# A change to a kernel

A Trainium2 kernel in raw Bass. Each change is traced through the code before it is run; then its result is given, and at the end why.

## The inputs

From the reference program:

~~~python
D_MODEL = 1024
BATCH = 1
SEQ = 1024
DEPTH = 1
DEC_BATCH = 8
DEC_SEQ = 8
PAST_LEN = 8192
PAGE_SIZE = 128
H_A = 4
DK_A = 128
DV_A = 256
W_A_QK = H_A * DK_A
W_A_V = H_A * DV_A
H_B = 8
DK_B = 128
DV_B = 128
W_B_QK = H_B * DK_B
W_B_V = H_B * DV_B
CONV_W = 4
C_CONV = 2 * W_B_QK + W_B_V
D_FF = 4 * D_MODEL
PLE_DIM = 256
MLSTM_CHUNK = 64
GDN_CHUNK = 64
EPS = 1e-6
F_BIAS_LO = 3.0
F_BIAS_HI = 6.0
IN_SIZES = (W_A_QK, W_A_QK, W_A_V, H_A, H_A, W_A_V, C_CONV, H_B, H_B, W_B_V, D_MODEL, D_MODEL)
N_IN = sum(IN_SIZES)
kernel_name = 'hybrid_mlstm_gdn_decode_step'
_drawn_inputs = setup_inputs
def setup_inputs(seed: int = 0) -> dict:
    key = jax.random.key(seed)
    ks = jax.random.split(key, 32)
    f32 = jnp.float32
    def nrm(k, shape, s):
        return (s * jax.random.normal(k, shape, dtype=f32)).astype(f32)
    dt = jnp.exp(jax.random.uniform(ks[16], (DEPTH, H_B), minval=math.log(1e-3), maxval=math.log(1e-1), dtype=f32))
    return {
        'x_prompt': nrm(ks[0], (BATCH, SEQ, D_MODEL), 1.0),
        'x_sample': nrm(ks[1], (DEC_BATCH, DEC_SEQ, D_MODEL), 1.0),
        'p_prompt': nrm(ks[2], (DEPTH, BATCH, SEQ, PLE_DIM), 1.0),
        'p_sample': nrm(ks[3], (DEPTH, DEC_BATCH, DEC_SEQ, PLE_DIM), 1.0),
        'state_mlstm_C': nrm(ks[4], (DEPTH, DEC_BATCH, H_A, DK_A, DV_A), 0.5),
        'state_mlstm_n': nrm(ks[5], (DEPTH, DEC_BATCH, H_A, DK_A), 0.5),
        'state_mlstm_m': 1.0 + nrm(ks[6], (DEPTH, DEC_BATCH, H_A), 0.5),
        'state_gdn_S': nrm(ks[7], (DEPTH, DEC_BATCH, H_B, DK_B, DV_B), 0.3),
        'state_gdn_conv': nrm(ks[8], (DEPTH, DEC_BATCH, CONV_W - 1, C_CONV), 1.0),
        'g_mix': 1.0 + nrm(ks[9], (DEPTH, D_MODEL), 0.05),
        'w_in': nrm(ks[10], (DEPTH, D_MODEL, N_IN), D_MODEL ** -0.5),
        'b_igate': nrm(ks[11], (DEPTH, H_A), 0.1),
        'b_fgate': jnp.linspace(F_BIAS_LO, F_BIAS_HI, H_A, dtype=f32)[None, :] + nrm(ks[12], (DEPTH, H_A), 0.1),
        'g_norm_a': 1.0 + nrm(ks[13], (DEPTH, W_A_V), 0.05),
        'conv_w': nrm(ks[14], (DEPTH, CONV_W, C_CONV), CONV_W ** -0.5),
        'a_log': jnp.log(jax.random.uniform(ks[15], (DEPTH, H_B), minval=1.0, maxval=16.0, dtype=f32)),
        'dt_bias': dt + jnp.log(-jnp.expm1(-dt)),
        'g_norm_b': 1.0 + nrm(ks[17], (DEPTH, DV_B), 0.05),
        'w_pa': nrm(ks[18], (DEPTH, W_A_V, D_MODEL), W_A_V ** -0.5),
        'w_pb': nrm(ks[19], (DEPTH, W_B_V, D_MODEL), W_B_V ** -0.5),
        'w_out': nrm(ks[20], (DEPTH, D_MODEL, D_MODEL), D_MODEL ** -0.5),
        'g_ffn': 1.0 + nrm(ks[21], (DEPTH, D_MODEL), 0.05),
        'w_up': nrm(ks[22], (DEPTH, D_MODEL, D_FF), D_MODEL ** -0.5),
        'w_down': nrm(ks[23], (DEPTH, D_FF, D_MODEL), D_FF ** -0.5),
        'g_ple': 1.0 + nrm(ks[24], (DEPTH, D_MODEL), 0.05),
        'w_pg': nrm(ks[25], (DEPTH, D_MODEL, D_MODEL), D_MODEL ** -0.5),
        'w_pp': nrm(ks[26], (DEPTH, PLE_DIM, D_MODEL), PLE_DIM ** -0.5),
        'g_final': 1.0 + nrm(ks[27], (D_MODEL,), 0.05),
    }
def setup_inputs(seed=0):
    import zlib
    import numpy as np
    out = dict(_drawn_inputs(seed))
    spreads = {}
    factors = {'g_norm_a': 3.872, 'g_norm_b': 3.759, 'g_ple': 30.338}
    for name, (base, spread) in spreads.items():
        noise = np.random.default_rng([zlib.crc32(name.encode()), seed]).standard_normal(out[name].shape)
        drawn = base * np.exp(spread * noise) if base else spread * noise
        out[name] = __import__('jax').numpy.asarray(drawn.astype(out[name].dtype))
    for name, factor in factors.items():
        out[name] = (out[name] * factor).astype(out[name].dtype)
    return out
~~~

## The kernel

This version passes the check below. Parts that the changes do not touch are left out, as marked.

~~~python
from contextlib import ExitStack
from math import log
import concourse.bass as bass
from concourse import mybir
F32 = mybir.dt.float32
F32R = mybir.dt.float32r
ALU = mybir.AluOpType
ACT = mybir.ActivationFunctionType
AX_X = mybir.AxisListType.X
P = 128
D = 1024
KT = D // P
SEQ = 1024
NB, NS = 8, 8
T = SEQ + NB * NS
L = 128
NC = SEQ // L
NCH = NC + 1
TP = NCH * L
# ... lines 20 to 22 left out
H_B, DV_B = 8, 128
# ... lines 24 to 39 left out
    def __init__(self, sem, per=1):
        self.sem, self.per = sem, per
# ... lines 42 to 46 left out
def wait(eng, ev, turn, n):
    eng.wait_ge(ev.sem, ev.at(turn, n))
class Chain:
    def __init__(self, eng, sem, per=0):
        self.eng, self.sem, self.per, self.turn, self.n = eng, sem, per, 0, 0
# ... lines 52 to 59 left out
class Banks:
    def __init__(self, tensors, slots, sem, name):
        self.tensors, self.slots = tensors, {s: i for i, s in enumerate(slots)}
        nb = len(tensors)
        self.uses = [len(range(b, len(slots), nb)) for b in range(nb)]
        self.full = [sem(f"{name}_full{b}") for b in range(nb)]
        self.took = [sem(f"{name}_taken{b}") for b in range(nb)]
    def _at(self, turn, slot):
        i = self.slots[slot]
        b = i % len(self.tensors)
        return b, turn * self.uses[b] + i // len(self.tensors)
    def tile(self, slot):
        return self.tensors[self.slots[slot] % len(self.tensors)]
    def claim(self, pe, turn, slot, *needs):
# ... lines 74 to 78 left out
        for nb, m in counts.items():
            m = turn * self.uses[nb] + m
            if not isinstance(m, int) or m > 0:
                pe.wait_ge(self.took[nb], m)
        return self.tensors[b]
    def filled(self, ins, slot):
        ins.then_inc(self.full[self.slots[slot] % len(self.tensors)], 1)
# ... lines 86 to 92 left out
    def release(self, ins, slot):
        ins.then_inc(self.took[self.slots[slot] % len(self.tensors)], 1)
# ... lines 95 to 106 left out
class Weights:
    def __init__(self, sb, sem, name, per, raw_slots=1, skip=0, split=None):
# ... lines 109 to 118 left out
    def load(self, eng, h, j, src, kt=KT):
        n = self.count(h, j)
        if not (isinstance(n, int) and n < self.rs):
# ... lines 122 to 125 left out
    def split_hi(self, dve, h, j, banks, kt=KT, after=None):
# ... lines 127 to 133 left out
        elif not (isinstance(n, int) and n < 2):
            banks.read(dve, h - 1, ("dense", j - 2 + self.per, NG - 1))
        dve.tensor_copy(self.hi[j % 2][:, 0:kt, :], self.raw[j % self.rs][:, 0:kt, :]).then_inc(self.hi_done, 1)
    def split_lo(self, pool, h, j, kt=KT):
        n = self.count(h, j)
        pool.wait_ge(self.hi_done, n + 1)
        pool.tensor_tensor(self.lo[j % 2][:, 0:kt, :], self.raw[j % self.rs][:, 0:kt, :],
                           self.hi[j % 2][:, 0:kt, :], ALU.subtract).then_inc(self.lo_done, 1)
    def ready(self, pe, h, j):
        n = self.count(h, j) + 1
        if not isinstance(n, int) or n > 0:
# ... lines 145 to 164 left out
def build(nc, x_prompt, x_sample, p_prompt, p_sample, state_C, state_n, state_m, state_S, state_conv, g_mix, w_in,
# ... lines 166 to 168 left out
    ctx = ExitStack()
# ... lines 170 to 178 left out
    def event(name, per=1):
        return Event(sem(name), per)
# ... lines 181 to 184 left out
    def sbuf_in(stack):
        return lambda name, shape, dt=F32: stack.enter_context(nc.sbuf_tensor(name, shape, dt))
    XT = scratch("XT", (KT, P, T))
    ROWS_A = scratch("ROWS_A", (H_A, 2, TP))
    DECS_A = scratch("DECS_A", (H_A, 16))
    ROWS_B = scratch("ROWS_B", (3, H_B, TP))
# ... lines 191 to 193 left out
    with ctx:
        ctx.enter_context(nc.allow_non_contiguous_dma(reason="small vectors, loaded once"))
        keep = sbuf_in(ctx)
        psum = [ctx.enter_context(nc.psum_tensor(f"bank{b}", [P, 512], F32)) for b in range(8)]
        ident = keep("ident", [P, P])
        ones = keep("ones", [P, P])
# ... lines 200 to 203 left out
        with ExitStack() as alias:
            hraw = sbuf_in(alias)("hraw", [P, 2 * KT * T])
        hs = ctx.enter_context(ExitStack())
        hbuf = sbuf_in(hs)
        hhi = hbuf("hhi", [P, KT, T], F32R)
        hlo = hbuf("hlo", [P, KT, T], F32R)
        gts = hs.enter_context(ExitStack())
        gbuf = sbuf_in(gts)
# ... lines 212 to 217 left out
        with ExitStack() as alias:
            gwbuf = sbuf_in(alias)
            GWH = gwbuf("gw_hi", [P, KT, P], F32R)
            GWL = gwbuf("gw_lo", [P, KT, P], F32R)
        CARRIED = 3 * TP + 4 * KT * P
        with ExitStack() as alias:
# ... lines 224 to 229 stand in the diff
        def prologue():
            with ExitStack() as st:
                sb = sbuf_in(st)
                sb("gw_room", [P, 2 * KT * P])
                xrow = sb("xrow", [P, NCH, D])
                xT = sb("xT", [P, KT, T])
                sq = [sb(f"sq{i}", [P, D]) for i in range(3)]
# ... lines 237 to 262 left out
                with nc.Block() as block:
# ... lines 264 to 280 left out
                    def _(pool):
                        pool.memset(ones[:], 1.0).then_inc(s_const, 1)
# ... lines 283 to 298 left out
                        pool.affine_select(out=ohb[:], in_=ones[:, 0:NB], compare_op=ALU.is_ge, fill=0.0, base=0,
# ... lines 300 to 347 left out
                    def _(act):
                        def copy(o, i):
                            return act.activation(o, i, ACT.Copy)
                        def square(c):
# ... lines 352 to 356 left out
                            act.activation(sq[c % 3][0:w, :], xrow[0:w, c, :], ACT.Square).then_inc(s_sq, 1)
# ... lines 358 to 394 left out
                    def _(dve):
                        def reduce(c):
                            w = rows(c)
                            dve.wait_ge(s_sq, c + 1)
                            dve.tensor_reduce(ssq[0:w, c:c + 1], sq[c % 3][0:w, :], AX_X, ALU.add).then_inc(s_ss, 1)
# ... lines 400 to 408 left out
                        def low(g, k):
# ... lines 410 to 412 left out
                            dve.scalar_tensor_tensor(hlo[:, k, a:a + w], psum[n % 6][:, 0:w], gm[:, k:k + 1],
                                                     hhi[:, k, a:a + w], ALU.mult, ALU.subtract).then_inc(s_hlo, 1)
# ... lines 415 to 433 left out
                        dve.tensor_tensor(GWL[:], gwr[:], GWH[:], ALU.subtract).then_inc(s_gl, 1)
# ... lines 435 to 439 left out
        def gates(sb):
# ... lines 441 to 459 left out
            R = [sb(f"g_r{i}", [P, TP]) for i in range(4)]
# ... lines 461 to 465 left out
            s_e, s_rows, s_t, s_tc = sem("gate_exponents"), sem("gate_stored"), sem("gate_turned"), sem("gate_copied")
# ... lines 467 to 477 left out
            class gate:
# ... lines 479 to 546 left out
                def softplus(act):
# ... lines 548 to 554 left out
                    act.activation(A[:], A[:], ACT.Ln, bias=ones[:, 0:1]).then_inc(s_act, 1)
# ... lines 556 to 584 left out
                def cumulate(dve):
# ... lines 586 to 594 left out
                    dve.memset(R[2][RF:RF + 32, T:TP], 1.0)
# ... lines 596 to 608 left out
                def exponents(dve):
# ... lines 610 to 622 left out
                    dve.tensor_tensor(R[3][f, 0:T], CUM[f, :], M[f, :], ALU.subtract).then_inc(s_e, 1)
                    dve.tensor_tensor(R[0][f, 0:T], IR[f, :], CUM[f, :], ALU.subtract).then_inc(s_e, 1)
                    dve.tensor_tensor(CD[f, :], CLAST[f, :], MLAST[f, :], ALU.subtract).then_inc(s_dve, 1)
# ... lines 626 to 630 left out
                    dve.tensor_tensor(prompt(R[1], RA), over_tokens(CLAST[a, 0:NC], L), prompt(CUM, RA), ALU.subtract)
                    dve.tensor_tensor(sample(R[1], RA), over_tokens(CLAST[a, NC:16], NS), sample(CUM, RA),
                                      ALU.subtract).then_inc(s_e, 1)
# ... lines 634 to 650 left out
        def delta():
            OFFS = (O_QKV + H_B * DK, O_QKV, O_QKV + 2 * H_B * DK, O_Z)
            TAP = (1, 0, 2)
            K_, Q_, V_, Z_, AK_, AQ_, AV_ = range(7)
            NEXT = {AK_: (H_B - 1, 4), AQ_: (H_B, 1), AV_: (H_B, 2)}
            S8, NB8 = 8, P // 8
            LOW = 3
            def dense(j):
                return [("dense", j, g) for g in range(NG)]
            def normed(j):
                return [("n", j, g) for g in range(NG)]
# ... lines 662 to 668 stand in the diff
                else:
                    slots += dense(Z_)[:1] + thirds("e0") + dense(Z_)[1:] + thirds("kt", "p2", "vt")
# ... lines 671 to 677 stand in the diff
            early = dense(Q_) + dense(V_) + dense(Z_)[:2] + normed(Q_) + thirds("p1") + dense(Z_)[2:] + dense(K_)[:2]
            early += [("rep", 0), ("rep", 1)] + dense(K_)[2:] + thirds("e0", "kt", "p2", "vt")
            early += order(True)[order(True).index(("z", LOW, 0)):]
            FB = Banks(psum[0:3], dense(K_), sem, "b_first")
            KB0 = Banks(psum[6:8], normed(K_), sem, "b_first_norm")
# ... lines 683 to 686 left out
            def ring(h):
                if isinstance(h, int) and h in (-2, -1, 0, H_B - 1):
# ... lines 689 to 698 left out
            with ExitStack() as st:
                sb = sbuf_in(st)
                sb("b_carried", [P, CARRIED])
                KN, QN, VS = CK, CQ, CV0
# ... lines 703 to 707 left out
                SM = sb("b_sm", [P, LEVELS - LOW, P])
# ... lines 709 to 711 left out
                gb, gbh = sb("b_gb", [P, 1]), sb("b_gbh", [P, 1])
                with ExitStack() as gst:
                    gate = gates(sbuf_in(gst))
                ZS = sb("b_z", [P, T])
# ... lines 716 to 722 stand in the diff
                REP8, AR = DM[:, 0:NCH * S8 * S8], DM[:, NCH * S8 * S8:2 * NCH * S8 * S8]
                GL = sb("b_gl", [P, 16])
                G8 = sb("b_g8", [P, NCH * S8])
                X8 = sb("b_x8", [P, NCH, S8])
                PR = sb("b_pr", [P, NCH, S8])
                S = [sb(f"b_s{i}", [P, P]) for i in range(2)]
                U = [sb(f"b_u{i}", [P, P]) for i in range(2)]
# ... lines 730 to 732 left out
                MASKS = 4 + 4 * (LEVELS - LOW)
# ... lines 734 to 738 left out
                s_hb = landed("b_out_stored")
                taps, hgs = event("b_taps_ready"), event("b_hg_ready")
                halos = event("b_halo_ready", 3)
                tap0 = event("b_tap0", 3)
# ... lines 743 to 748 stand in the diff
                gl = event("b_gl_ready")
                dx, dt = event("b_exponents", 3), event("b_decays", 3)
                diag, base, e0 = event("b_at_diagonal", 6), event("b_base", 3), event("b_e0")
                subst = event("b_substituted", 1 + 2 * (S8 - 1))
                masked = event("b_masked_ready")
                um, sgl = event("b_um_ready"), event("b_ss_decayed")
                osum, half = event("b_o_sums", 2), event("b_gb_halved")
                onorm, oscaled = event("b_o_norms", 2), event("b_o_scaled")
# ... lines 757 to 764 left out
                with nc.Block() as block:
                    @block.sync
                    def _(sp):
                        def slab(h, j, pos, head):
                            WS.load(sp, h, pos, win[:, bass.ds(head * P + OFFS[j], P)])
                        def row(h, i):
                            sp.dma_start((GAM, EG, KB)[i][:], ROWS_B[i, bass.ds(h, 1), :].to_broadcast([P, TP])).then_inc(s_row[i].sem, 16)
# ... lines 772 to 785 left out
                        def turn(h, scan, nxt):
                            if nxt:
# ... lines 788 to 790 left out
                                read(sp, h, ("p1", 2))
# ... lines 792 to 811 left out
                            if nxt:
                                slab(h + 1, V_, 2, h + 1)
# ... lines 814 to 822 left out
                        slab(0, V_, 2, 0)
# ... lines 824 to 832 left out
                        read(sp, 0, ("p1", 2))
# ... lines 834 to 838 left out
                        slab(1, V_, 2, 1)
# ... lines 840 to 848 left out
                    def _(pool):
# ... lines 850 to 853 left out
                        for x in (KN, QN, VS):
                            pool.memset(x[:, T:TP], 0.0).then_inc(s_mask, 1)
                        for l in range(LOW, LEVELS):
                            pool.memset(SM[:, l - LOW, :], 0.0).then_inc(s_mask, 1)
                        pool.affine_select(out=off[:], in_=ones[:], compare_op=ALU.not_equal, fill=0.0, base=0,
                                           pattern=[[-1, P]], channel_multiplier=1).then_inc(s_mask, 1)
                        n = 4 + LEVELS - LOW
                        pool.wait_ge(s_mask, n)
                        for l in range(LOW, LEVELS):
                            s = 1 << l
                            m = SM[:, l - LOW, :]
# ... lines 865 to 877 left out
                        def unit_lower(h):
                            for t in range(3):
                                v = three(third(AT, t))
                                taken(pool, h, ("p1", t))
# ... lines 882 to 891 stand in the diff
                            wait(pool, s_row[1], h, 1)
                            if scan:
                                SB.taken(pool, h - 1, ("o", NC))
# ... lines 895 to 905 stand in the diff
                        unit_lower(0)
                        turn(0, False, True)
                        with pool.Fori(1, H_B - 1) as h:
                            turn(h, True, True)
                        turn(H_B - 1, True, False)
                    @block.tensor
                    def _(pe):
# ... lines 913 to 915 left out
                        def filled(ins, h, slot):
                            ring(h)[0].filled(ins, slot)
                        def group(h, j, g, wh, pos, cuts=()):
# ... lines 919 to 928 left out
                            filled(WS.product(pe, pos, out, hhi[:, :, a:a + w], hlo[:, :, a:a + w], first=k), h, slot)
                        def whole(h, j, g, wh, pos):
                            for _ in group(h, j, g, wh, pos):
                                pass
                        def woven(h, j, g, wh, pos, steps):
                            for _ in group(h, j, g, wh, pos, (3, 6)):
# ... lines 935 to 944 stand in the diff
                                if c % 3 == 0:
                                    taken(pe, h, ("wk", c // 3))
                                u = SB.claim(pe, h, ("u", c))[:, 0:P]
                                if c == NC:
# ... lines 949 to 957 left out
                                SB.filled(ins, ("u", c))
                                yield
                                if c < NC:
                                    s = SB.claim(pe, h, ("s", c), ("u", c))[:, 0:P]
                                    SB.filled(pe.matmul(s, KD[:, a:a + L], U[c % 2][:], start=True, stop=True), ("s", c))
# ... lines 963 to 969 left out
                                SB.filled(ins, ("o", c))
                                yield
                            wait(pe, um, h, 1)
                            for i in range(2):
                                s = SB.claim(pe, h, (f"s{i}", NC))
                                SB.filled(pe.matmul(s[:], KD[:, NC * L:TP], UM[:, 512 * i:512 * i + 512], start=True, stop=True),
                                          (f"s{i}", NC))
                            yield
                        def scan_turn(h):
                            wait(pe, oscaled, h, 1)
                            for t in range(3):
# ... lines 981 to 984 left out
                                SB.filled(ins, ("turn", t))
                        def of_chunks(h, slot, lhs, rhs, needs=(), transpose=False, n=3):
# ... lines 987 to 995 left out
                            filled(ins, h, slot)
# ... lines 997 to 1002 left out
                        def replicated(h):
                            wait(pe, base, h, 3)
                            for i, (a, w) in enumerate(((0, 512), (512, NCH * S8 * S8 - 512))):
                                bank = claim(h, ("rep", i))
                                filled(pe.matmul(bank[:, 0:w], BO[:], REP8[:, a:a + w], start=True, stop=True), h, ("rep", i))
                        def level(h, l):
                            for t in range(3):
                                if l == LOW:
                                    wait(pe, diag, h, 2 * t + 2)
                                of_chunks(h, ("z", l, t), AT, DM, [("e0", t) if l == LOW else ("d", l - 1, t)], n=parts(t))
# ... lines 1013 to 1017 left out
                        def turn(h, scan, nxt):
                            steps = scan_steps(h - 1) if scan else iter(())
                            wait(pe, kb, h, 1)
                            products(h, "p1", KN, KB)
                            for g in range(NG):
                                woven(h, Q_, g, h, 1, steps)
# ... lines 1024 to 1031 stand in the diff
                                woven(h, Z_, 0, h, 3, steps)
                            wait(pe, e0, h, 1)
                            turned(h, "e0", E)
                            for g in range(1, NG):
# ... lines 1036 to 1044 left out
                                whole(h, Z_, 1, h, 4)
                            wait(pe, silus, h, 3)
                            turned(h, "vt", VS)
                            if nxt:
# ... lines 1049 to 1055 stand in the diff
                        def first_turn():
                            gate.product(pe)
                            for g in range(NG):
                                whole(-1, K_, g, 0, 0)
                            for g in range(NG):
                                whole(0, Q_, g, 0, 1)
                            for g in range(2):
                                whole(0, V_, g, 0, 2)
# ... lines 1064 to 1068 left out
                            whole(0, V_, 2, 0, 2)
# ... lines 1070 to 1076 left out
                            products(0, "p1", KN, KB)
# ... lines 1078 to 1084 left out
                            turned(0, "kt", KN)
                            wait(pe, kn, 0, 2)
                            products(0, "p2", KN, QN)
                            wait(pe, silus, 0, 3)
# ... lines 1089 to 1095 stand in the diff
                            gate.copied(pe)
                        first_turn()
                        for t in range(3):
                            taken(pe, 0, ("wk", t))
# ... lines 1100 to 1104 left out
                        steps = scan_steps(H_B - 1)
                        for j in (AK_, AQ_):
                            for g in range(NG):
                                woven(H_B - 1, j, g, *NEXT[j], steps)
                        whole(H_B - 1, AV_, 0, *NEXT[AV_])
                        for _ in steps:
# ... lines 1111 to 1115 left out
                    def _(act):
# ... lines 1117 to 1134 left out
                        def first_tap(r, h, j):
# ... lines 1136 to 1139 left out
                            elif not (isinstance(h, int) and h == 0):
# ... lines 1141 to 1144 left out
                                           seq(XPB)[:, :, NS:SP_LEN], ACT.Copy)
                        def silu(h, j, dst):
                            wait(act, cv, h, 3 * j + 3)
                            act.activation(dst[:, 0:SEQ], CV[:, 0:SEQ], ACT.Silu)
                            act.activation(sequences(dst), seq(CV)[:, :, 0:NS], ACT.Silu).then_inc(silus.sem, 1)
                        def squares(h, j, src):
                            wait(act, silus, h, j + 1)
                            act.activation(SQ[:, 0:T], src[:, 0:T], ACT.Square).then_inc(sq.sem, 1)
                        def logs(r, j):
                            for g, (a, w) in enumerate(GROUPS):
                                src = read(act, r, ("n", j, g))
                                release(act.activation(SQ[:, a:a + w], src[:, 0:w], ACT.Ln, bias=eps[:]), r, ("n", j, g))
                        def exps(r, j):
                            for g in range(NG):
                                taken(act, r, ("n", j, g))
                            act.activation(SQ[:, 0:T], SQ[:, 0:T], ACT.Exp, scale=-0.5, bias=(zero, lnq)[j][:]).then_inc(rn.sem, 1)
# ... lines 1161 to 1191 left out
                        def turn(h, scan, nxt):
# ... lines 1193 to 1222 left out
                            halo(h, V_)
                            copy_out(h, V_, 0)
                            if scan:
                                u_copy(h - 1, 7)
                            copy_out(h, V_, 1)
# ... lines 1228 to 1230 left out
                            copy_out(h, V_, 2)
                            if scan:
                                o_copy(h - 1, NC)
                            first_tap(h, h, V_)
# ... lines 1235 to 1254 left out
                            silu(h, V_, VS)
# ... lines 1256 to 1266 left out
                        def levels(h, nxt):
                            for l in range(LOW, LEVELS):
                                for t in range(3):
                                    evict(h, ("e", l, t), E, parts(t))
# ... lines 1271 to 1281 stand in the diff
                        def replicas(h):
                            for i, (a, w) in enumerate(((0, 512), (512, NCH * S8 * S8 - 512))):
                                src = read(act, h, ("rep", i))
                                release(act.activation(AR[:, a:a + w], src[:, 0:w], ACT.Copy), h, ("rep", i))
                        def first_turn():
# ... lines 1287 to 1307 left out
                            halo(0, V_)
                            for g in range(NG):
                                copy_out(0, V_, g)
                            first_tap(0, 0, V_)
# ... lines 1312 to 1322 left out
                            silu(0, V_, VS)
# ... lines 1324 to 1336 left out
                        def ahead(j, g):
                            a, w = GROUPS[g]
                            src = read(act, H_B - 1, ("dense", j, g))
                            ins = act.activation((KN, QN, VS)[j - AK_][:, a:a + w], src[:, 0:w], ACT.Copy,
# ... lines 1341 to 1354 left out
                    def _(dve):
# ... lines 1356 to 1374 left out
                        def unit(h, j, x):
                            wait(dve, rn, h, j + 1)
                            dve.tensor_tensor(x[:, 0:T], x[:, 0:T], SQ[:, 0:T], ALU.mult).then_inc(kn.sem, 1)
# ... lines 1378 to 1381 left out
                        def state(h, c):
                            if c == 0:
                                wait(dve, gl, h, 1)
                            if c < 2 and not (isinstance(h, int) and h == 0):
# ... lines 1386 to 1420 left out
                        def lower(h):
                            for t in range(3):
                                wait(dve, dt, h, t + 1)
                                src = read(dve, h, ("p1", t))
                                release(dve.tensor_tensor(third(AT, t), src[:, 0:384], third(DT, t), ALU.mult), h, ("p1", t))
# ... lines 1426 to 1436 left out
                        def substitute(h):
                            dve.tensor_copy(X8[:], over_chunks(I8[:], NCH)).then_inc(subst.sem, 1)
                            taken(dve, h, ("rep", 0))
                            taken(dve, h, ("rep", 1))
# ... lines 1441 to 1471 left out
                        def level(h, l):
                            if l == LOW:
                                wait(dve, qd, h, 1)
                            for t in range(3):
                                n = parts(t)
                                src = read(dve, h, ("z", l, t))[:, 0:n * L].rearrange("p (c t) -> p c t", c=n)
                                release(dve.tensor_tensor(three(third(Z, t))[:, 0:n], src, over_chunks(SM[:, l - LOW, :], n),
# ... lines 1479 to 1488 left out
                        def turn(h, scan, nxt):
# ... lines 1490 to 1513 left out
                            split(h, 4, h, V_)
                            if scan:
                                out_sums(h - 1)
                            for i in range(1, W):
                                conv(h, V_, i)
# ... lines 1519 to 1535 left out
                        def rest(h, nxt, last):
                            level(h, LOW)
# ... lines 1538 to 1541 left out
                            level(h, LOW + 1)
                            level(h, LOW + 2)
                            level(h, LOW + 3)
# ... lines 1545 to 1556 left out
                        blk(dve.scalar_tensor_tensor(BM[:], ident[:], 2.0, BO[:], ALU.mult, ALU.subtract))
# ... lines 1558 to 1573 left out
                        split(0, 4, 0, V_)
                        lower(0)
                        for i in range(1, W):
                            conv(0, V_, i)
# ... lines 1578 to 1604 left out
        def mlstm():
            NJ = 6
            E1 = DV_A + 1
            K_, Q_, VA_, VB_, OA_, OB_ = range(NJ)
            def dense(j):
                return [("dense", j, g) for g in range(NG)]
            def order(nxt):
                slots = dense(VB_)
                for t in range(3):
                    slots += [("dense", OA_, t)] + [(n, t) for n in ("kt", "va", "vb", "p")]
                return slots + dense(OB_) + (dense(K_) + dense(Q_) + dense(VA_) if nxt else [])
# ... lines 1616 to 1620 left out
            def ring(h):
                if isinstance(h, int) and h == H_A - 1:
# ... lines 1623 to 1632 left out
            with ExitStack() as st:
                sb = sbuf_in(st)
# ... lines 1635 to 1637 left out
                V1 = sb("a_v1", [P, TP])
                OG = [sb(f"a_o{i}", [P, T]) for i in range(2)]
                ROW, WIN = sb("a_row", [P, TP]), sb("a_win", [P, TP])
                DECS, DALL = sb("a_dec", [P, 16]), sb("a_decs", [P, H_A * 16])
                ST = sb("a_st", [P, TP])
                KW = sb("a_kw", [P, TP])
# ... lines 1644 to 1662 left out
                hg = event("a_scalars_ready")
                dx, dw, qi = event("a_exponents", 3), event("a_weights", 3), event("a_q_decayed")
                qm, vm, csd = event("a_qm_ready"), event("a_vm_ready"), event("a_cs_decayed")
                fin = event("a_fin_step", NL)
                lnr = event("a_norms", 2)
                hsc, gh, og = event("a_scaled"), event("a_gain_ready"), event("a_gate_ready")
# ... lines 1669 to 1673 left out
                with nc.Block() as block:
                    @block.sync
                    def _(sp):
# ... lines 1677 to 1680 left out
                        def row(h, i):
                            src = ROWS_A[bass.ds(h, 1), i]
                            sp.dma_start((ROW, WIN)[i][:], src.to_broadcast([P, TP])).then_inc(s_row[i].sem, 16)
# ... lines 1684 to 1714 left out
                    def _(pool):
                        for x in (V1,):
                            pool.memset(x[:, T:TP], 0.0).then_inc(s_init, 1)
# ... lines 1718 to 1730 left out
                    def _(pe):
# ... lines 1732 to 1734 left out
                        def filled(ins, h, slot):
                            ring(h)[0].filled(ins, slot)
                        def group(r, h, j, g, cuts=()):
# ... lines 1738 to 1747 left out
                            filled(WS.product(pe, j, out, hhi[:, :, a:a + w], hlo[:, :, a:a + w], first=k), r, slot)
# ... lines 1749 to 1751 left out
                        def woven(r, h, j, g, steps):
                            for _ in group(r, h, j, g, (3, 6)):
                                next(steps, None)
                            next(steps, None)
                        def turned(h, slot, x):
# ... lines 1757 to 1761 left out
                            filled(ins, h, slot)
                        def matrices(h, t):
# ... lines 1764 to 1770 left out
                            filled(ins, h, ("p", t))
                        def scan_steps(h):
                            for c in range(NC):
# ... lines 1774 to 1780 left out
                                SB.filled(pe.matmul(bank[:, 0:E1], KW[:, a:a + L], VT[:, c, :], start=True, stop=True), ("c", c))
# ... lines 1782 to 1785 left out
                                SB.filled(ins, ("num", c))
# ... lines 1787 to 1794 left out
                            SB.filled(ins, ("num", NC))
                            yield
                            wait(pe, vm, h, 1)
                            for b in range(NB):
                                bank = SB.claim(pe, h, ("cs", b))
                                SB.filled(pe.matmul(bank[:, 0:E1], KW[:, a:a + L], VM[:, b, :], start=True, stop=True), ("cs", b))
                                yield
                        def outputs(h, t):
                            if t == 0:
                                wait(pe, hsc, h, 1)
                            for n, e in (("ta", 0), ("tb", P)):
# ... lines 1806 to 1808 left out
                                SB.filled(ins, (n, t))
                        def turn(h, later, nxt):
# ... lines 1811 to 1827 left out
                            steps = scan_steps(h)
                            for g in range(NG):
                                woven(h, h, OB_, g, steps)
                            if nxt:
                                for g in range(NG):
                                    woven(h, h + 1, K_, g, steps)
                                for g in range(NG):
                                    whole(h, h + 1, Q_, g)
                            else:
                                for _ in steps:
# ... lines 1838 to 2034 left out
        def tail():
# ... lines 2036 to 2048 left out
            with ExitStack() as st:
                sb = sbuf_in(st)
                WS = Weights(sb, sem, "t_w", per=2)
                rhi = sb("t_rhi", [P, KT, T], F32R)
                with ExitStack() as alias:
                    rraw = sbuf_in(alias)("t_rraw", [P, KT, T])
# ... lines 2055 to 2079 left out
                bhi, blo = event("t_branch_hi", KT), event("t_branch_lo", 4)
                blod = event("t_branch_lo_dve", 4)
                mixed = event("t_mix_product", NG)
                mhi, mlo, mlop = event("t_mix_hi"), event("t_mix_lo"), event("t_mix_lo_pool")
                s_x = [landed(f"t_x{i}_landed") for i in range(2)]
                nhi_ = [event(f"t_n{i}_hi", KT) for i in range(2)]
                nlo_ = [event(f"t_n{i}_lo", KT) for i in range(2)]
# ... lines 2087 to 2100 left out
                with nc.Block() as block:
# ... lines 2102 to 2169 left out
                    def _(pool):
                        def branch(i, s):
                            for k in range(0, KT, 2):
# ... lines 2173 to 2175 left out
                                pool.tensor_tensor(NLO[:, k, :], rraw[:, k, :], NHI[:, k, :], ALU.subtract).then_inc(blo.sem, 1)
# ... lines 2177 to 2195 left out
                        for k in range(0, KT, 2):
                            wait(pool, mhi, 0, k + 1)
                            pool.tensor_tensor(ULO[:, k, :], XM[:, k, :], UHI[:, k, :], ALU.subtract).then_inc(mlop.sem, 1)
# ... lines 2199 to 2214 left out
                        pool.tensor_tensor(PPLO, PPRAW, PPHI, ALU.subtract).then_inc(pplo.sem, 1)
# ... lines 2216 to 2220 left out
                    def _(pe):
# ... lines 2222 to 2236 left out
                        def slab_by_tile(s, j, hi, lo, need):
                            WS.ready(pe, s, j)
                            slots = [("dense", j, g) for g in range(NG)]
# ... lines 2240 to 2345 left out
                    def _(act):
# ... lines 2347 to 2356 left out
                        def square(i, m, s, j):
# ... lines 2358 to 2361 left out
                            act.activation(dst, XM[:, m, :], ACT.Square).then_inc(sq_[i].sem, 1)
# ... lines 2363 to 2385 left out
                        def relu_squared(f):
                            for m in range(KT):
                                for g, (a, w) in enumerate(GROUPS):
# ... lines 2389 to 2392 left out
                                    act.activation(ACC[:, a:a + w], V[:, a:a + w], ACT.Square).then_inc(rsq.sem, 1)
# ... lines 2394 to 2398 left out
                        for m in range(KT):
# ... lines 2400 to 2409 left out
                            act.activation(dst, XM[:, m, :], ACT.Square).then_inc(sq_[2].sem, 1)
# ... lines 2411 to 2423 left out
                    def _(dve):
                        def branch(i, s):
                            for k in range(KT):
# ... lines 2427 to 2431 left out
                                if k % 2:
                                    wait(dve, bhi, i, k + 1)
                                    dve.tensor_tensor(NLO[:, k, :], rraw[:, k, :], NHI[:, k, :], ALU.subtract).then_inc(blod.sem, 1)
# ... lines 2435 to 2451 left out
                                B.release(dve.tensor_tensor(x, x, G2[:, a:a + w], ALU.add), ("dense", 0, g))
                        def mix_split(k):
                            dve.tensor_copy(UHI[:, k, :], XM[:, k, :]).then_inc(mhi.sem, 1)
                            if k % 2:
                                wait(dve, mhi, 0, k + 1)
                                dve.tensor_tensor(ULO[:, k, :], XM[:, k, :], UHI[:, k, :], ALU.subtract).then_inc(mlo.sem, 1)
                        def mix_last():
                            s, k, G2 = S_OUT - 1, KT - 1, GB2[(KT - 1) % 2]
                            for g, (a, w) in enumerate(GROUPS):
# ... lines 2461 to 2466 left out
                                B.release(dve.tensor_tensor(x, x, G2[:, a:a + w], ALU.add), ("dense", 1, g))
# ... lines 2468 to 2470 left out
                                dve.tensor_tensor(ULO[:, k, a:a + w], x, UHI[:, k, a:a + w], ALU.subtract).then_inc(mlo.sem, 1)
# ... lines 2472 to 2476 left out
                        def n_split(i, m, s, j):
# ... lines 2478 to 2481 left out
                            dve.scalar_tensor_tensor(NLO[:, m, :], XM[:, m, :], g_[:, m:m + 1], NHI[:, m, :], ALU.mult,
                                                     ALU.subtract).then_inc(nlo_[i].sem, 1)
                        def relu(f, m, lead):
# ... lines 2485 to 2494 left out
                            for g, (a, w) in enumerate(GROUPS):
# ... lines 2496 to 2499 left out
                                dve.tensor_tensor(ULO[:, m, a:a + w], ACC[:, a:a + w], UHI[:, m, a:a + w],
                                                  ALU.subtract).then_inc(ulo.sem, 1)
# ... lines 2502 to 2561 left out
                                B.release(dve.tensor_tensor(V2[:, a:a + w], src[:, 0:w], GR[:, a:a + w], ALU.mult), ("dense", j, g))
# ... lines 2563 to 2629 left out
~~~

## The check

Each version is built for the chip and then run in the instruction-level simulator with its race detector on. The run must end, and the outputs must be finite and agree with the reference within bounds. A version can fail by a data race, a semaphore race, a deadlock, NaN or inf, wrong values, a read of memory that it has not written, or a refusal by the build. The simulator fills memory that was never written with NaN and refuses most reads of bytes that still belong to an earlier tile. The race detector takes semaphore waits and drains, with what follows from them, as order. Queue order serves between TensorE's matmuls and transposes, except in the row-tile case below; on another engine it does not order a compute instruction's write after an earlier compute instruction's read, whatever the distance. It also counts as data races, when nothing orders them, two engines on one PSUM bank and 32-partition quadrant, reads included; two matmuls from different row tiles of one tiling mode into one bank and quadrant; and two Pool instructions in which different Q7 cores both read or both write the same 16 partitions, the cores being counted from each operand's start partition. A wait on an engine's compute instruction covers its earlier compute instructions. Most reads of SBUF or PSUM bytes last written under another tensor's name are refused, padding included.

## Change 1, to the kernel above

~~~diff
--- before.py
+++ after.py
@@ -224,6 +224,10 @@
             cbuf = sbuf_in(alias)
             CK, CQ, CV0 = (cbuf(n, [P, TP]) for n in ("c_k", "c_q", "c_v0"))
             CW = [[cbuf(f"c_{n}{s}", [P, KT, P], F32R) for s in range(2)] for n in ("hi", "lo")]
+        with ExitStack() as alias:
+            cbuf = sbuf_in(alias)
+            cbuf("c_before_v0", [P, 2 * TP])
+            CSQ = cbuf("c_sq_lo", [P, TP], F32R)
         RI, RF, RA, RB = 0, 32, 64, 96
         GATES = ((O_I, H_A, RI), (O_F, H_A, RF), (O_A, H_B, RA), (O_BETA, H_B, RB))
         ROOTS = [[(P, slice(0, 3))], [(P, slice(3, 6))], [(P, slice(6, NC)), (NB * NS, slice(NC, NCH))]]
@@ -662,7 +666,7 @@
             def thirds(*names):
                 return [(n, t) for n in names for t in range(3)]
             def order(nxt):
-                slots = thirds("p1") + dense(Q_) + [("rep", 0), ("rep", 1)] + dense(V_)[:2] + normed(Q_) + dense(V_)[2:]
+                slots = thirds("p1") + dense(Q_) + [("rep", 0), ("rep", 1)] + dense(V_) + normed(Q_)
                 if nxt:
                     slots += dense(K_)[:1] + thirds("e0") + dense(K_)[1:] + dense(Z_)[:1] + thirds("kt", "p2")
                     slots += dense(Z_)[1:2] + thirds("vt") + dense(Z_)[2:]
@@ -671,7 +675,7 @@
                 for l in range(LOW, LEVELS):
                     slots += [("z", l, t) for t in range(3)] + [("e", l, t) for t in range(3)]
                     slots += [("d", l, t) for t in range(3)] if l < LEVELS - 1 else []
-                    slots += normed(K_) if nxt and l == LOW else []
+                    slots += normed(K_) if nxt and l == LOW + 1 else []
                 return slots + thirds("wk") + ([] if nxt else dense(AK_) + dense(AQ_) + dense(AV_))
             scan = [(n, c) for c in range(NCH) for n in (("u", "s", "o") if c < NC else ("u", "o", "s0", "s1"))] + \
                    [("turn", t) for t in range(3)]
@@ -716,7 +720,8 @@
                 GAM, EG, KB = (sb(n, [P, TP]) for n in ("b_gam", "b_eg", "b_kb"))
                 DT, QKT, AT, DM, E = (sb(n, [P, TP]) for n in ("b_dt", "b_qkt", "b_at", "b_d", "b_e"))
                 Z = QN
-                SQ = VS
+                SQ, SQL = VS, CSQ
+                SQH = sb("b_sq_hi", [P, T], F32R)
                 KD, KBE, BV, WKT, QD = (sb(n, [P, TP]) for n in ("b_kd", "b_kbe", "b_bv", "b_wkt", "b_qd"))
                 O = KBE
                 UM = DM
@@ -743,6 +748,7 @@
                 cv = event("b_conv_step", 9)
                 silus = event("b_silu", 3)
                 sq = event("b_squares", 2)
+                sqh, sql = event("b_squares_hi", 2), event("b_squares_lo", 2)
                 rn = event("b_norms", 2)
                 kn = event("b_unit", 2)
                 kb, qd = event("b_kb_ready"), event("b_qd_ready")
@@ -882,10 +888,16 @@
                                 pool.tensor_tensor(v, v, over_chunks(off[:]), ALU.mult).then_inc(diag.sem, 1)
                                 wait(pool, diag, h, 2 * t + 1)
                                 pool.tensor_tensor(v, v, over_chunks(ident[:]), ALU.add).then_inc(diag.sem, 1)
+                        def split_squares(h, j):
+                            wait(pool, sq, h, j + 1)
+                            pool.tensor_copy(SQH[:], SQ[:, 0:T]).then_inc(sqh.sem, 1)
+                            wait(pool, sqh, h, j + 1)
+                            pool.tensor_tensor(SQL[:, 0:T], SQ[:, 0:T], SQH[:], ALU.subtract).then_inc(sql.sem, 1)
                         def turn(h, scan, nxt):
                             if scan:
                                 unit_lower(h)
                                 WS.split_lo(pool, h, 3)
+                                split_squares(h, Q_)
                             if nxt:
                                 WS.split_lo(pool, h, 4)
                             wait(pool, kn, h, 2)
@@ -895,11 +907,14 @@
                             pool.tensor_tensor(QD[:], QN[:], EG[:], ALU.mult).then_inc(qd.sem, 1)
                             if nxt:
                                 WS.split_lo(pool, h + 1, 1)
+                                split_squares(h + 1, K_)
                                 WS.split_lo(pool, h + 1, 2)
                             else:
                                 for n in ((h, 4), (h + 1, 1), (h + 1, 2), (h + 1, 3)):
                                     WS.split_lo(pool, *n)
+                        split_squares(0, K_)
                         WS.split_lo(pool, 0, 3)
+                        split_squares(0, Q_)
                         pool.wait_ge(gate.done, 1)
                         pool.memset(WKM[:], 0.0).then_inc(s_zero, 1)
                         pool.memset(QDM[:], 0.0).then_inc(s_zero, 1)
@@ -935,10 +950,11 @@
                                 next(steps, None)
                             next(steps, None)
                         def norm(ring_h, h, j):
-                            wait(pe, sq, h, j + 1)
+                            wait(pe, sql, h, j + 1)
                             for g, (a, w) in enumerate(GROUPS):
                                 bank = claim(ring_h, ("n", j, g))
-                                filled(pe.matmul(bank[:, 0:w], ones[:], SQ[:, a:a + w], start=True, stop=True), ring_h, ("n", j, g))
+                                pe.matmul(bank[:, 0:w], ones[:].bitcast(F32R), SQL[:, a:a + w], start=True, stop=False)
+                                filled(pe.matmul(bank[:, 0:w], ones[:].bitcast(F32R), SQH[:, a:a + w], start=False, stop=True), ring_h, ("n", j, g))
                         def scan_steps(h):
                             for c in range(NCH):
                                 a = c * L
@@ -1024,8 +1040,8 @@
                             replicated(h)
                             for g in range(2):
                                 woven(h, V_, g, h, 2, steps)
+                            woven(h, V_, 2, h, 2, steps)
                             norm(h, h, Q_)
-                            woven(h, V_, 2, h, 2, steps)
                             if nxt:
                                 woven(h, K_, 0, h, 3, steps)
                             else:
@@ -1049,7 +1065,7 @@
                                 whole(h, Z_, 2, h, 4)
                             for l in range(LOW, LEVELS):
                                 level(h, l)
-                                if nxt and l == LOW:
+                                if nxt and l == LOW + 1:
                                     norm(h, h + 1, K_)
                             for t in range(3):
                                 of_chunks(h, ("wk", t), KBE, E, [("e", LEVELS - 1, t), ("kt", t)])
@@ -1089,7 +1105,7 @@
                             turned(0, "vt", VS)
                             for l in range(LOW, LEVELS):
                                 level(0, l)
-                                if l == LOW:
+                                if l == LOW + 1:
                                     norm(0, 1, K_)
                             for t in range(3):
                                 of_chunks(0, ("wk", t), KBE, E, [("e", LEVELS - 1, t), ("kt", t)])
@@ -1271,11 +1287,10 @@
                                 if l < LEVELS - 1:
                                     for t in range(3):
                                         evict(h, ("d", l, t), DM, parts(t))
-                                if nxt and l == LOW:
+                                if nxt and l == LOW + 1:
                                     logs(h, K_)
-                                if nxt and l == LOW + 1:
+                                if nxt and l == LOW + 2:
                                     exps(h, K_)
-                                if nxt and l == LOW + 2:
                                     decays(h + 1)
                             for t in range(3):
                                 evict(h, ("wk", t), WKT, scale=-1.0)
~~~

### Trace

1. Hunks, in order:
   - Adds an alias `c_sq_lo`, `[P, TP]` F32R, behind a `2 * TP` spacer.
   - `order`: all three V slots now precede `normed(Q_)`.
   - `order`: `normed(K_)` moves from level LOW to LOW + 1.
   - `SQL = CSQ`, plus a new buffer `b_sq_hi` `[P, T]`.
   - New events `sqh` and `sql`, two per turn.
   - Pool gains `split_squares`, called for heads 0 to 7 for K and Q.
   - `norm` waits on `sql` and issues two F32R matmuls per group.
   - PE puts V group 2 before norm Q, and norm K after level LOW + 1 in both turn forms.
   - ACT moves `logs` to LOW + 1 and `exps` to LOW + 2, where `decays` already was.

2. Placement of CSQ. `CK, CQ, CV0` are three `[P, TP]` tensors from the alias base. TP = 9 * 128 = 1152, so each takes 4608 B and CV0 starts at 9216 B. The spacer is also 2 * 1152 * 4 = 9216 B. CSQ therefore lies exactly on CV0, which is VS and SQ. The subtract `SQL[:, 0:T] = SQ[:, 0:T] - SQH` is an exact in-place operation under two names. Each lane uses the same address and dtype width, and the copy's completion is waited for with `wait(pool, sqh, h, j + 1)`.

3. Does a read meet the wrong name? PE reads SQL and SQH, last written by Pool under those names. `logs` reads PSUM and writes SQ over each group; `exps` then reads SQ, again written as c_v0. `unit` reads SQ after the exponential. Later `silu(h, V_, VS)` writes 0:SEQ and the sample columns, and `turned(…"vt", VS)` reads them. Columns T:TP = 1088:1152 were set by `pool.memset(x[:, T:TP], 0.0)` under c_v0. SQL is written only in 0:T, so that padding keeps its name.

4. Is the overlay ordered? ACT squares give `sq`; Pool copies, waits, subtracts and gives `sql`; PE waits for `sql`. The filled increment is on the second matmul. TensorE matmuls complete in program order, as the Trainium skill's tensor page states, so it covers the first as well. ACT's Ln write of a group follows `read(act, r, ("n", j, g))`, after both matmuls of that group. The next group's Ln waits for its own slot.

5. Reuse of SQH. The write for (h, Q) must follow PE's reads for (h, K) and Pool's own subtract. The chain is subtract, `sql`, PE, full bank, ACT logs, exps, squares Q, `sq`, Pool copy. It relies on squares Q being issued on ACT after exps K. They share SQ, so any valid schedule needs that, but the line itself is in a part left out. The same chain covers the next head.

6. Event counts. Each event has two per turn. Head 0: K and Q come directly before `gate.done`. Turn 0 (scan False, nxt True) gives (1, K). A middle turn h = 3 gives (3, Q) and then (4, K). Turn 7 (scan True, nxt False) gives (7, Q) only. The order K0, Q0, K1, Q1, …, K7, Q7 makes 16 increments, matching `wait(pe, sql, h, j + 1)` for j = 0, 1. Only Pool increments them.

7. Slot order of Q. Early code uses psum[6:8] apart from the main ring, which suggests six ring banks; the ring's own line is left out. On six: p1 takes banks 0-2, Q 3-5, rep 0-1, V 2-4, norm Q 5, 0, 1, and K0 bank 2. The norm claims need Q group 2 and both replicas taken. PE issue order equals slot order. `early` keeps its own order, V, Z[:2], normed Q, which is unchanged.

8. Can Pool's `unit_lower(h)` before `split_squares(h, Q_)` close a cycle? It needs p1 taken, that is DVE `lower(h)`. If `lower` stood after `unit(h, Q_)`, DVE would wait on norm Q, which waits on Pool. But rep and V reuse p1's banks before norm Q, so `lower` already had to precede it. That suspicion closes. `WS.split_lo(pool, h, 3)` needs DVE's split of slab 3, whose position is in left-out lines. Slab 3 reuses Q's slot, which is free once the Q products end.

9. V group 2 now runs before norm Q, with scan steps woven in. At three steps per group, Q takes steps 1 to 9 and V0, V1 take 10 to 15. V2 therefore holds steps 16 to 18: o7, u8 and o8. Would ACT wait in `logs(h, Q_)` before supplying u_copy 7 or 8? The printed ACT order is copy_out V0, u_copy 7, copy_out V1, three lines left out, copy_out V2, o_copy NC. The place of `logs(h, Q_)` is not printed. In the first turn the early slots put normed Q after V. Nothing printed shows a cycle.

10. K norm. PE levels are l = 3, 4, 5, 6 if LEVELS is 7. Slots give z, e, d of level 4 and then n. PE does level 4 then `norm(h, h + 1, K_)`; ACT evicts level 4 then runs `logs`. All three agree, and `first_turn` changed alike. `exps` now comes after level 5. DVE prints `level(h, LOW + 1)`, `LOW + 2`, `LOW + 3` in succession, so no `unit` sits between them and no DVE wait on rn blocks level 5. Before the change `exps` already followed the level-4 evictions, so `unit` was never before level 4.

11. Pool path to (h + 1, K): QD, `split_lo(h + 1, 1)`, then `split_squares`. PE needs it after level 4 and before level 5. DVE's split of (h + 1, 1) must then stand before level 5, either in the four lines after level LOW or earlier. Those lines are left out. In a middle turn the slot it reuses is K's, released well before the levels.

12. Operands. Pool touches only SBUF here. Both F32R moving operands are written under F32R tensors. The stationary `ones[:].bitcast(F32R)` holds 1.0, written by an F32 memset; its value is exact. The Trainium skill does not say whether a producer must be F32R. Start True then False accumulates lo + hi, close to the fp32 sum. Growth is 1088 * 4 = 4352 B per partition; the total cannot be formed.

13. Weighing. No printed line gives a race, a foreign read or a count error. The remaining risks are a hang through left-out DVE or ACT positions (steps 8, 9, 11) and a refusal of the bitcast operand or of the space. The riskiest new access is the in-place SQL write over SQ, closed by `wait(pe, sql, h, j + 1)` and ACT's read of the norm bank before Ln. The forecast is that the version passes.

Verdict before the run: it passes the check (chance of passing: 71 in 100).

### Result

The version failed with a data race.

~~~text
RaceCondition: Single-core race (core 0)
WRITE(b_sq_hi) without proper synchronization with prior op WRITE(g_r0) which is DVE instruction #90, but this WRITE is only synchronized with DVE instructions through #80.
Prior Instruction I-4454 : DVE TensorTensor out=[dt.float32@g_r0_set+36864:[[1152, 32], [1, 1088]]] in=[dt.float32@g_i_set+34816:[[1088, 32], [1, 1088]], dt.float32@g_cum_set+34816:[[1088, 32], [1, 1088]]] op=AluOpType.subtract  update:S[gate_exponents]++1
Current Instruction I-822 :  PL TensorCopy wait:S[b_squares]>=1 out=[dt.float32r@b_sq_hi_set:[[1088, 128], [1, 1088]]] in=[dt.float32@c_v0_set:[[1152, 128], [1, 1088]]]  update:S[b_squares_hi]++1
~~~

## Trying a fix

The earlier write is DVE instruction #90, `R[0][f, 0:T] = IR[f, :] - CUM[f, :]`: offset 36864 is partition 32 times row 1152. The later one is Pool's head-0 copy into `SQH`, ordered only through DVE #80. The change allocates `b_sq_hi` after the `gst` stack closes, so it reuses bytes of `g_r0`, while `split_squares(0, K_)` and `split_squares(0, Q_)` stand before `pool.wait_ge(gate.done, 1)`. The first call's `sq` wait does not cover the gate exponents. The repair must keep these bytes away from unfinished gate work. Allocating `SQH` before `gates` covers both calls. Moving the calls behind `gate.done` could close a cycle, because the left-out DVE order may put `unit(0, K_)`, which needs the norm, before the exponents.

~~~diff
--- before.py
+++ after.py
@@ -715,4 +715,5 @@
                 BO, BM = sb("b_bo", [P, P]), sb("b_bm", [P, P])
                 gb, gbh = sb("b_gb", [P, 1]), sb("b_gbh", [P, 1])
+                SQH = sb("b_sq_hi", [P, T], F32R)
                 with ExitStack() as gst:
                     gate = gates(sbuf_in(gst))
@@ -722,5 +723,4 @@
                 Z = QN
                 SQ, SQL = VS, CSQ
-                SQH = sb("b_sq_hi", [P, T], F32R)
                 KD, KBE, BV, WKT, QD = (sb(n, [P, TP]) for n in ("b_kd", "b_kbe", "b_bv", "b_wkt", "b_qd"))
                 O = KBE
~~~

`SQH` now stays allocated while the gate buffers live, so the two cannot overlap. Gate buffers and later tensors all start 4352 B higher than in the passing kernel, which restores their offsets to each other. The final space total equals the failing version's; only the gate-phase peak grows, and it is likely the smaller one. No wait changes, so the move adds no cycle. A later race or hang that the first stop hid remains the main risk. Chance of passing: 77 in 100.

The patched version passed the check.

The pass confirms that keeping `b_sq_hi` out of the gate scratch removes the race; the patched version was not run on a chip. The patch cures the fault by placement, adds no wait and keeps every part of the change. It gives up reuse of 4352 B per partition during the gate phase. That a wait on `gate.done` could have closed a cycle was a guess at left-out DVE lines, and no run tested it.

## Why change 1 failed

The deciding rule comes from the check: two writes to the same bytes by different engines need a semaphore wait or a drain, or what follows from them, between them. Before the change, Pool's printed memsets of `WKM` and `QDM` stood behind `pool.wait_ge(gate.done, 1)`, while `SM`, which Pool writes ahead of that wait, is allocated before `gates`.

A chip would be exposed too: the Trainium skill's overview calls unsynced concurrent access to the same memory a real hazard. Either the gate rows or the high squares could be overwritten.

The trace in hindsight. Step 6 recorded that both head-0 splits "come directly before `gate.done`" and used the fact only for counting. Step 5 asked about reuse of SQH only against its own earlier uses, never about who held its bytes first, and step 12 treated the buffer as 4352 B of growth.

The printed code shows the risk: the `gst` block closes before `ZS`, and SQH follows it, while VS sits in the carried area outside the gate scratch. The exact overlap with `g_r0` rests on partly unprinted sizes, but the missing wait on `gate.done` was visible.

Step 13 is therefore false in saying that no printed line gives a race and in naming the in-place SQL write as the riskiest access. Step 3's statement that PE reads SQH as last written by Pool was not assured at head 0 before the repair, since the unordered gate subtract could write the same bytes afterwards. Step 2's placement and step 6's sixteen increments hold, and the patched version relies on both.

To carry over. When a new buffer is allocated after a closed scratch scope whose users still run in the same block, check that each engine's first write to it, head 0 included, is ordered after the scratch's last access to the shared bytes, for instance by a wait on its completion event; if it is not, allocate the buffer before the scope, or add such a wait where it closes no cycle.
